# A change to a kernel

A Trainium2 kernel in raw Bass. Each change is traced through the code before it is run; then its result is given, and at the end why.

## The inputs

From the reference program:

~~~python
D_MODEL = 1024
BATCH = 1
SEQ = 256
DEPTH = 2
GRID_W = 64
CTX_LEN = 256
ATT_HEADS = 8
ATT_KV_HEADS = 2
ATT_HEAD_DIM = 64
ATT_GROUP = ATT_HEADS // ATT_KV_HEADS
WINDOW = 128
ATT_BLOCK = 128
ATT_SPAN = ATT_BLOCK + 2 * WINDOW
ROPE_THETA = 10000.0
ML_HEADS = 4
ML_QK_DIM = 64
ML_V_DIM = 128
ML_CHUNK = 64
ML_CONV = 5
GATE_CAP = 15.0
ATT_WIDTH = ATT_HEADS * ATT_HEAD_DIM
ATT_KV_WIDTH = ATT_KV_HEADS * ATT_HEAD_DIM
ML_QK_WIDTH = ML_HEADS * ML_QK_DIM
ML_WIDTH = ML_HEADS * ML_V_DIM
ML_GATES = 4 * ML_HEADS
MIX_WIDTH = ATT_WIDTH + ML_WIDTH
SPLIT_SIZES = (ATT_WIDTH, ATT_KV_WIDTH, ATT_KV_WIDTH, ML_QK_WIDTH, ML_QK_WIDTH, ML_WIDTH, ML_WIDTH, ML_GATES)
IN_WIDTH = ATT_WIDTH + 2 * ATT_KV_WIDTH + 2 * ML_QK_WIDTH + 2 * ML_WIDTH + ML_GATES
FFN_DIM = 2816
N_EXPERTS = 8
TOP_K = 2
EPS = 1e-6
HEAD_DIM = 64
N_MIX_HEADS = D_MODEL // HEAD_DIM
CONV_WIDTH = D_MODEL // 4
CONV_GROUPS = CONV_WIDTH // HEAD_DIM
RET_HEADS = (N_MIX_HEADS - CONV_GROUPS) // 2
def setup_inputs(seed=0):
    out = dict(first_inputs(seed))
    for name, value in second_inputs(seed + 1).items():
        if name != "x":
            out[name + "_2"] = value
    return out
def setup_inputs(seed=0):
    import zlib
    import numpy as np
    out = dict(_drawn_inputs(seed))
    spreads = {}
    factors = {'norm1_g': 3.488,
     'norm2_g': 3.143,
     'conv_b': 7.092,
     'attn_sink': 8.0,
     'g_att': 5.706,
     'g_ml': 7.583,
     'b_router': 8.0,
     'rel_bias_2': 5.198}
    for name, (base, spread) in spreads.items():
        noise = np.random.default_rng([zlib.crc32(name.encode()), seed]).standard_normal(out[name].shape)
        drawn = base * np.exp(spread * noise) if base else spread * noise
        out[name] = jnp.asarray(drawn.astype(out[name].dtype))
    for name, factor in factors.items():
        out[name] = (out[name] * factor).astype(out[name].dtype)
    return out
~~~

## The kernel

This version passes the check below. Parts that the changes do not touch are left out, as marked.

~~~python
import math
import numpy as np
import concourse.bass as bass
from concourse import mybir
from contextlib import ExitStack
F32 = mybir.dt.float32
F32R = mybir.dt.float32r
BF16 = mybir.dt.bfloat16
ALU = mybir.AluOpType
ACT = mybir.ActivationFunctionType
AX = mybir.AxisListType
RING = 4
SLOT = 2048
UNITS = 3
UNIT = 1024
FF = 2816
NF = FF // 128
# ... lines 18 to 21 left out
LN_EPS = 1e-5
# ... lines 23 to 31 left out
    at, out = 0, {}
# ... lines 33 to 42 left out
    at, out = 0, {}
# ... lines 44 to 129 left out
    def up(self, *keys, free=()):
        self.n += 1
        for k in keys:
            self.value[k] = self.n
        for t in free:
            self.value["free", t] = self.n
        return self.sem, 1
# ... lines 137 to 139 left out
    def at(self, *key):
        if self.known:
            return self.sem, self.value[key]
        return self.sem, 0
    def now(self):
        return self.sem, self.n
# ... lines 146 to 148 left out
    def wait_ge(self, sem, value):
        if self.seen.get(id(sem), 0) < value:
            self.seen[id(sem)] = value
            self.e.wait_ge(sem, value)
# ... lines 153 to 170 left out
        for _ in range(min(n, len(todo))):
# ... lines 172 to 398 left out
    for st in steps:
# ... lines 400 to 405 left out
        self.at, self.plan, self.held, self.n = {}, [], [], 0
        self.unit, self.units, self.stage_of, self.first, self.last = {}, [], [], {}, []
        used = SLOT
        stage, stretch = None, 0
        for st in single(steps):
# ... lines 411 to 440 left out
def build(nc, np_cols, nc_cols):
    ctx = ExitStack()
    steps = schedule()
    W = Stream(steps)
    with ctx:
# ... lines 446 to 449 left out
        sums = Signal(sem("sums_done"))
        vec = Signal(sem("vector_done"))
# ... lines 452 to 473 left out
        CB = sb("constb", 384, BF16)
        with nc.sbuf_tensor("XTr", [128, 8 * 512], F32R) as XTr:
            pass
        XT = sb("XT", 8 * 512)
        with nc.sbuf_tensor("HTr", [128, 8 * 512], F32R) as HTr:
            pass
        HT = sb("HT", 8 * 512)
# ... lines 481 to 487 left out
        def share(*tensors):
            with ExitStack() as part:
                return [part.enter_context(nc.sbuf_tensor(n_, [128, w_], d_)) for n_, w_, d_ in tensors]
        CROW, JUNK, arena = share(("CROW", 2048, F32), ("JUNK", 2048, BF16), ("arena", 24432, F32))
        _, _, G0, AS0, HH0, GSH0, GSL0, _, UH0, UL0 = share(
# ... lines 493 to 499 left out
        UH2, UL2, XHt, XLt, arena2 = share(("UH2", UNITS * UNIT, F32R), ("UL2", UNITS * UNIT, F32R),
                                           ("XH", 2048, F32R), ("XL", 2048, F32R), ("arena2", 17700, F32))
        keep = [("k0", UNITS * UNIT, F32R), ("k1", UNITS * UNIT, F32R), ("k2", 2048, F32R), ("k3", 2048, F32R)]
        _, _, _, _, Gh2, Gl2, CV = share(*keep, ("Gh2", NF * 256, F32R), ("Gl2", NF * 256, F32R), ("CV", 2624, F32))
        banks = [ctx.enter_context(nc.psum_tensor(f"bank{i}", [128, 512], F32)) for i in range(8)]
        players, _ = param_layout()
        clay, _ = const_layout()
        n_cs = nc_cols - 2048
        def par(name, i=0, w=1, rows=128):
            o = players[name][0] + i
            return PR[0:rows, o:o + w]
        def con(name, i=0, w=None, rows=128):
            o, full = clay[name]
            w = full if w is None else w
            o += i
            if o >= n_cs:
                return CD[0:rows, o - n_cs:o - n_cs + w]
            return CS[0:rows, o:o + w]
        def view(t, off, *dims):
            n = 1
            for d in dims:
                n *= d
            a = t[:, off:off + n]
            if len(dims) == 1:
                return a
            names = "abcd"[:len(dims)]
            return a.rearrange(f"p ({' '.join(names)}) -> p {' '.join(names)}",
                               **{names[i]: dims[i] for i in range(len(dims))})
        X = view(XT, 0, 8, 512)
        H = view(HT, 0, 8, 512)
        xs = slice(256, 512)
# ... lines 531 to 536 left out
        IB, WM0, WM1 = CB[:, 0:128], CB[:, 128:256], CB[:, 256:384]
# ... lines 538 to 556 left out
        DEN, HRT, EMT = view(TOK, 8, 8, 4), view(TOK, 40, 4, 4), view(TOK, 56, 4, 8)
# ... lines 558 to 599 left out
        LT = H[0:8, 0, 0:256]
        rt = view(small, 16, 13, 2, 8)
        oh1, oh2, v1, v2, tm, l2, wv, cw, sel, pos = (rt[:, i] for i in range(10))
        wr = view(PR, players["wr"][0], 8, 8)
        SIZE = small[0:1, 240:241]
# ... lines 605 to 610 stand in the diff
        RG = view(arena2, 3072, 3, 256)
        MQ = view(arena2, 3840, 3, 256)
        MK = view(arena2, 4608, 6, 256)
        MV = view(arena2, 6144, 2, 384)
        CBb = view(arena2, 6912, 2, 256)
        CC = view(arena2, 7424, 2, 256)
        ZC = view(arena2, 7936, 2, 260)
        TMP2 = view(arena2, 8456, 2, 256)
        RO = view(arena2, 8968, 3, 256)
        PB2 = view(arena2, 9736, 3, 256)
        PT2 = view(arena2, 10504, 4, 2, 128)
        SWR2 = view(arena2, 11528, 6, 2, 256)
        TK = view(arena2, 14600, 3, 256)
        SS = view(arena2, 15368, 3, 256)
        RR = view(arena2, 15368, 3, 256)
# ... lines 626 to 632 left out
        def wap(piece, c=0, w=None):
            n, off, full = W.at[piece]
            o = (n % RING) * SLOT + off + c
            return ring[:, o:o + (full if w is None else w)]
        def loaded(piece):
            n = W.at[piece][0]
            return s_ring[n % RING], 16 * (n // RING + 1)
        def unit(piece):
            u = W.unit[piece]
# ... lines 642 to 654 left out
        bank, holder, prior = {}, {}, {}
# ... lines 656 to 662 left out
                if ("free", prior[tile]) in signal.value:
                    w.wait_ge(*signal.at("free", prior[tile]))
# ... lines 665 to 671 left out
        def psum(tile):
            return banks[bank.get(tile, 0)]
# ... lines 674 to 688 left out
        def tensor_program(e):
            w = Lane(e)
            def mm(out, lhsT, rhs, start, stop):
                return e.matmul(out, lhsT, rhs, start=start, stop=stop, skip_group_check=True)
# ... lines 693 to 698 stand in the diff
                    w.wait_ge(*lo_ready.at(u))
                for k in range(8):
                    w.wait_ge(*ready(k))
                    c = slice(128 * k, 128 * k + 128)
# ... lines 703 to 708 left out
            def moments(tile, nblk, nt, src):
                b = take(w, tile)
                for k in range(0, nblk, 2):
                    w.wait_ge(*pool.at("pair", tile, k))
                    for t in range(nt):
                        i = mm(b[:, t:t + 1], src(k)[:, 128 * t:128 * t + 128], con("one", 0, 1), k == 0 and t == 0,
# ... lines 715 to 719 left out
                b = psum(("wide", tile)) if taken else take(w, ("wide", tile))
# ... lines 721 to 723 left out
                i.then_inc(*sums.up(("wide", tile)))
                if not held:
                    give(("wide", tile))
            def spread_root(tile, nt, fill=0):
                b = take(w, ("wide", tile))
                idle(b, fill)
                w.wait_ge(*act.at("root", tile))
                everywhere(tile, 0, range(nt), taken=True)
# ... lines 732 to 750 left out
            def by_halves(st, tile, dst, hi, lo, ready):
                pieces = st[2]
                done = 0
                for n_, p in enumerate(pieces):
                    u, wh, wl = unit(p[0])
                    w.wait_ge(*lo_ready.at(u))
                    for j in range(len(p[3])):
# ... lines 758 to 760 left out
                        first, last_ = k == 0, n_ == len(pieces) - 1 and j == len(p[3]) - 1
# ... lines 762 to 880 left out
            def down_part(k, m):
                _, wh, wl = unit(("f2", k))
# ... lines 883 to 891 left out
                for k, at in ((0, pool.at("added", tile, 5)), (3, act.at("square", tile, 6)), (1, act.at("square", tile, 7))):
# ... lines 893 to 937 left out
                        tile = ("st", l, p, d, max(j, l))
# ... lines 939 to 1057 left out
            def up_unit(st, wide):
                _, e_, j, w_i, q, pieces = st
# ... lines 1060 to 1090 left out
            def down_unit(st, wide):
                _, e_, k, pieces = st
# ... lines 1093 to 1185 left out
            def out_block(l, ms, ks, keys=()):
                us = [unit(("wo2", l, k)) for k in ks]
                for u, _, _ in us:
                    w.wait_ge(*lo_ready.at(u))
                for m in ms:
                    dst = psum(("wo2", l, m // 2))[:, 256 * (m % 2):256 * (m % 2) + 256]
# ... lines 1192 to 1195 left out
                        i = mm(dst, wl[:, c], CATh[:, k, :], False, k == CAT_ORDER[-1])
                if keys:
                    i.then_inc(*sums.up(*keys))
            def norm(l, n):
# ... lines 1200 to 1221 stand in the diff
                if kind == "silu":
                    w.wait_ge(*pool.at("ones1"))
                    w.wait_ge(s_load[5], 16)
                    for j in range(4):
# ... lines 1226 to 1239 left out
                elif kind == "first_stats":
                    tile = ("stat", 0, "n1g")
                    b = take(w, tile)
                    w.wait_ge(*vec.at("added", tile, 7))
                    for t in range(4):
                        i = mm(b[:, t:t + 1], H[:, 0, 128 * t:128 * t + 128], con("one", 0, 1), True, True)
                    i.then_inc(*sums.up(tile))
                    give(tile)
                elif kind == "first_root":
                    spread_root(("stat", 0, "n1g"), 4)
# ... lines 1250 to 1346 left out
                elif kind == "vm":
                    _, l, part, tb = st
# ... lines 1349 to 1411 left out
                elif kind == "f2" and l < NF - 2:
                    k = l
                    u, _, _ = unit(("f2", k))
# ... lines 1415 to 1446 left out
                        w.wait_ge(*act.at("square", tile, k))
# ... lines 1448 to 1494 left out
        def scalar_program(e):
# ... lines 1496 to 1500 left out
            def apply(out, in_, func, bias=0.0, scale=1.0):
                return e.activation(out, in_, func, bias=bias, scale=scale)
            def split_high(now, ahead=UNITS + 1):
                stage = W.stage_of[now]
                while done_hi[0] < min(now + ahead, W.last[now]):
                    u, hi, _ = unit(W.units[done_hi[0]])
                    w.wait_ge(*loaded(W.units[u]))
                    if u - W.first[stage] >= UNITS:
                        w.wait_ge(*sums.at("unit", u - UNITS))
                    copy(hi, wap(W.units[u])).then_inc(*hi_ready.up((u,)))
                    done_hi[0] += 1
            def squares(tile, src, SQ, n, nblk, ready, before=None, bufs=4):
# ... lines 1513 to 1518 left out
                    apply(SQ[:, k % bufs, 0:n], src(k), ACT.Square).then_inc(*act.up(("square", tile, k)))
# ... lines 1520 to 1523 left out
                        w.wait_ge(*pool.at("added", tile, k - 3))
                    apply(SQ[:, 1 + (k - 1) % 3 if k else 0, 0:n], src(k), ACT.Square).then_inc(*act.up(("square", tile, k)))
            def root(tile, nt):
                w.wait_ge(*vec.at("recip", tile))
                apply(TOK[:, 0:nt], TOK[:, 0:nt], ACT.Sqrt).then_inc(*act.up(("root", tile)))
            def modulated(what, l, shift, name, t0, parts=False):
                for k in range(8):
                    w.wait_ge(*vec.at(what + "m", l, k))
                    for c, (u, v) in ((0, (256, 512)), (1, (0, 256))):
                        if u >= t0:
                            apply(H[:, k, u:v], H[:, k, u:v], ACT.Identity, bias=MD(l)[:, 8 * shift + k, c:c + 1],
                                  scale=MSV(l, name)[:, k, c:c + 1]).then_inc(*act.up((what, l, k)))
                    if parts:
                        w.wait_ge(*act.now())
                        copy(HH[:, k, :], H[:, k, :]).then_inc(*act.up(("hh", k)))
# ... lines 1539 to 1541 left out
            def attend(l, i):
# ... lines 1543 to 1554 left out
                if i < n_t:
# ... lines 1556 to 1563 left out
                    apply(col[:, 3:4], par(f"sink{l}", h), ACT.Exp, bias=col[:, 2:3]).then_inc(*act.up(("sink", l, i)))
            def beside(l, name):
                t0 = 256 * l
                lf = LF[0:4, :, :]
                if name == "convs":
                    for j in range(4):
# ... lines 1570 to 1573 left out
                        if j < 2:
                            apply(QM[:, j, lo:512], cv[:, j, lo:512], ACT.Silu, bias=bias).then_inc(*act.up(("convs", l)))
# ... lines 1576 to 1584 left out
                elif name == "lf_exp":
                    w.wait_ge(*act.at("g", l, 3))
                    apply(lf, lf, ACT.Exp, scale=-1.0).then_inc(*act.up(("lf_exp", l)))
                elif name == "lf_ln":
                    w.wait_ge(*act.at("lf_exp", l))
                    apply(lf, lf, ACT.Ln, bias=1.0).then_inc(*act.up(("lf_ln", l)))
                elif name == "em":
                    w.wait_ge(*vec.at("bcmx", l))
                    apply(BC[0:4, :, :], BC[0:4, :, :], ACT.Exp, scale=-1.0).then_inc(*act.up(("em", l)))
                elif name == "since_exp":
                    w.wait_ge(*vec.at("since", l))
                    apply(SINCE[0:4, :, :], SINCE[0:4, :, :], ACT.Exp).then_inc(*act.up(("since", l)))
                elif name == "kw_exp":
                    w.wait_ge(*vec.at("kw", l))
                    apply(KW, KW, ACT.Exp).then_inc(*act.up(("kw", l)))
                    apply(DECAY, DECAY, ACT.Exp).then_inc(*act.up(("decay", l)))
            def memory(l):
                t0 = 256 * l
                stat = ("stat", l, "att")
                def first_of(h):
                    g = 2 * h
                    w.wait_ge(*vec.at("den", l, g))
                    for t in range(2 * l, 4):
                        tile = ("num", l, g, t // 2)
                        apply(NT[:, t, 128 * h:128 * h + 128], psum(tile)[:, 129 * (t % 2):129 * (t % 2) + 128], ACT.Identity,
                              scale=DEN[:, g, t:t + 1]).then_inc(*act.up(("first", l, h), free=[tile]))
                def square_of(h):
# ... lines 1612 to 1614 left out
                    for t in range(2 * l, 4):
                        e.activation(HS[:, h % 2, 128 * t:128 * t + 128], NT[:, t, 128 * h:128 * h + 128], ACT.Square, bias=0.0,
                                     scale=1.0, accum_out=HRT[:, h, t:t + 1]).then_inc(*act.up(("hs", l, h)))
# ... lines 1618 to 1633 left out
                    tile = ("st", l, p, d, l)
# ... lines 1635 to 1670 left out
            def sized(part, wide):
                for st in part:
# ... lines 1673 to 1675 left out
                    elif kind == "gate":
# ... lines 1677 to 1681 left out
                        halves(wide, lambda h: apply(ASE[:, h, 0:cw_], psum(("ab", e_, j, h))[:, 0:cw_], ACT.Silu)).then_inc(
# ... lines 1683 to 1693 left out
                    elif kind == "down_end":
# ... lines 1695 to 1698 left out
                        for i in (2, 3, 0, 1) if wide else (0, 1):
                            done = apply(YSh[:, i // 2, 512 * (i % 2):512 * (i % 2) + 512], psum(("yb", e_, i))[:, :],
                                         ACT.Identity, scale=SI[:, e_, i // 2, 0:1])
# ... lines 1702 to 1705 left out
            def attend2(l, i):
# ... lines 1707 to 1714 left out
                if i < 12:
# ... lines 1716 to 1721 left out
                    e.activation(PB2[:, i % 3, 0:nk], SS[:, i % 3, 0:nk], ACT.Exp, bias=col[:, 2:3], scale=1.0,
                                 accum_out=col[:, 4:5]).then_inc(*act.up(("exp2", l, i)))
                if i >= 4:
                    h, qb = tiles2[i - 4]
                    if qb and h % 2:
# ... lines 1727 to 1738 stand in the diff
                    apply(X[:, k, xs] if end else XH[:, k, :], X[:, k, xs], ACT.Identity, bias=par(f"l{n + 1}b{l}", k)).then_inc(
                        *act.up(("normed", l, n, k) if end else ("xh",) + nxt + (k,)))
                for k in range(0 if end else 8):
                    w.wait_ge(*vec.at("xl", *nxt, k))
                    apply(X[:, k, xs], X[:, k, xs], ACT.Identity,
                          bias=par(f"l{n + 1}b{l}", k)).then_inc(*act.up(("normed", l, n, k)))
# ... lines 1745 to 1748 left out
            for st in steps:
                kind, l = st[0], st[1] if len(st) > 1 else None
                if kind == "silu":
                    apply(view(small, 0, 16), par("cond", 0, 16), ACT.Silu).then_inc(*act.up(("cond",)))
                    for j in range(4):
                        tile = ("crow", j)
                        w.wait_ge(*sums.at(*tile))
                        apply(CROW[:, 512 * j:512 * j + 512], psum(tile)[:, :], ACT.Silu).then_inc(
# ... lines 1757 to 1766 left out
                elif kind == "first_squares":
                    squares(("stat", 0, "n1g"), lambda k: X[:, k, :], H, 512, 8, lambda k: (s_load[2 if k < 4 else 8], 16), bufs=8)
                elif kind == "root":
# ... lines 1770 to 1781 left out
                elif kind == "evict":
# ... lines 1783 to 1792 left out
                    elif what == "gate":
                        w.wait_ge(*vec.at("bg", l))
                        w.wait_ge(*sums.at(*tile))
                        apply(GR[0:16, :], b[0:16, :], ACT.Tanh, bias=bg,
                              scale=1.0 / 15.0).then_inc(*act.up(tile, free=[tile]))
# ... lines 1798 to 1819 left out
                elif kind == "vm":
                    _, l, part, tb = st
# ... lines 1822 to 1827 left out
                elif kind == "gate_out":
                    t0 = 256 * l
                    for m in range(4):
                        w.wait_ge(*act.at("om", l, m))
                        apply(OM[:, m, t0:512], OM[:, m, t0:512], ACT.Sigmoid).then_inc(*act.up(("sig", l, m)))
# ... lines 1833 to 1858 left out
                elif kind == "ffn_gate":
# ... lines 1860 to 1863 left out
                    apply(AS[:, m % 2, :], psum(("f1", m))[:, :], ACT.Silu).then_inc(*act.up(("silu", m), free=[("f1", m)]))
# ... lines 1865 to 1873 left out
                elif kind == "route":
# ... lines 1875 to 1888 left out
                    apply(wv[:, :, 1:2], wv[:, :, 0:1], ACT.Exp).then_inc(*act.up(("ratio",)))
# ... lines 1890 to 1894 left out
                elif kind == "second":
                    act.note(("bar", "second"))
                    w.wait_ge(*sums.at("unit", W.first["second"] - 1))
                    split_high(W.first["second"], UNITS)
                    tile = ("stat", "second")
                    for k in range(8):
# ... lines 1901 to 1905 left out
                        apply(SQ2[:, (k + 1) % 6, :], X[:, k, xs], ACT.Square).then_inc(*act.up(("square", tile, k)))
                    root(tile, 2)
# ... lines 1908 to 1910 left out
                    for k in range(8):
                        w.wait_ge(*vec.at("fin", k))
                        copy(XH[:, k, :], X[:, k, xs]).then_inc(*act.up(("xh", 0, "in", k)))
                elif kind == "evict2":
                    tile = st[1]
                    what, l, m = tile
                    b = psum(tile)[:, 0:256]
                    if what == "rq":
# ... lines 1919 to 1924 stand in the diff
                    elif what == "cb":
                        evict(tile, CBb[:, m, :], b)
                    elif what == "cc":
                        evict(tile, CC[:, m, :], b)
                elif kind == "ret_out":
# ... lines 1930 to 1933 left out
                elif kind == "deviations":
                    for hp in range(3):
                        w.wait_ge(*vec.at("hm", l, hp))
                        apply(RR[:, hp, :], RO[:, hp, :], ACT.Square).then_inc(*act.up(("rr", l, hp)))
                elif kind == "roots":
# ... lines 1939 to 1946 stand in the diff
                    m = st[2]
                    i = m % 2
                    b = psum(("u", l, m))
                    w.wait_ge(*sums.at("u3", l, m))
                    w.wait_ge(*pool.at("pad", l))
# ... lines 1952 to 1955 left out
                    apply(AC_[:, i, :], AC_[:, i, :], ACT.Gelu).then_inc(*act.up(("gelu", l, m)))
# ... lines 1957 to 1959 left out
            for half in range(2):
                ks = slice(4 * half, 4 * half + 4)
                w.wait_ge(*act.at("normed", 1, 1, 4 * half + 3))
                e.dma_start(out_v[:, ks, :], X[:, ks, xs]).then_inc(s_out, 16)
            w.wait_ge(s_out, 32)
        def vector_program(e):
# ... lines 1966 to 1969 left out
            def tt(out, a, b, op):
                return e.tensor_tensor(out, a, b, op)
# ... lines 1972 to 1975 left out
            def stt(out, a, s, b, op0, op1):
                return e.scalar_tensor_tensor(out=out, in0=a, scalar=s, in1=b, op0=op0, op1=op1)
            def split_low(now, ahead=UNITS + 1):
                while done_lo[0] < min(now + ahead, W.last[now]):
                    u, hi, lo = unit(W.units[done_lo[0]])
                    w.wait_ge(*hi_ready.at(u))
                    tt(lo, wap(W.units[u]), hi.bitcast(F32), ALU.subtract).then_inc(*lo_ready.up((u,)))
                    done_lo[0] += 1
            def inverse(tile, nt, scale, eps):
                r = TOK[:, 0:nt]
                w.wait_ge(*sums.at(*tile))
                ts(r, psum(tile)[:, 0:nt], scale, eps, ALU.mult, ALU.add).then_inc(*vec.up(("eps", tile), free=[tile]))
                w.wait_ge(*vec.now())
                e.reciprocal(r, r).then_inc(*vec.up(("recip", tile)))
            def normalised(what, l, t0, ks=range(8)):
# ... lines 1991 to 1993 left out
                for k in ks:
                    tt(H[:, k, t0:512], X[:, k, t0:512], psum(wide)[:, 0:n], ALU.mult).then_inc(
# ... lines 1996 to 2001 left out
            def pump(l, m):
                piece = ("pump", l, m)
                w.wait_ge(*loaded(piece))
                for c in range(2):
# ... lines 2006 to 2008 left out
                    e.tensor_tensor_reduce(out=JUNK[:, 1024 * c:1024 * c + 1024], in0=wap(piece), in1=crow[:, c, :],
                                           scale=1.0, scalar=0.0, op0=ALU.mult, op1=ALU.add,
# ... lines 2011 to 2025 left out
            def largest(s, col, scale, sink, key, free=()):
                e.tensor_reduce(col[:, 0:1], s, AX.X, ALU.max).then_inc(*vec.up(key))
                w.wait_ge(*vec.now())
                if sink is not None:
                    ts(col[:, 1:2], col[:, 0:1], scale, sink, ALU.mult, ALU.max).then_inc(*vec.up(key))
                    w.wait_ge(*vec.now())
                    ts(col[:, 2:3], col[:, 1:2], -1.0, None, ALU.mult).then_inc(*vec.up(key))
                else:
                    ts(col[:, 2:3], col[:, 0:1], -scale, None, ALU.mult).then_inc(*vec.up(key))
# ... lines 2035 to 2061 left out
            def beside(l, name):
                t0 = 256 * l
                if name[:4] == "conv" and name != "convs":
# ... lines 2065 to 2069 left out
                    for i in range(5):
# ... lines 2071 to 2073 left out
                        else:
                            w.wait_ge(*vec.now())
                            stt(dst, src[:, s0:2, i:i + 256], c_, dst, ALU.mult, ALU.add).then_inc(*vec.up(("conv", l, j)))
# ... lines 2077 to 2095 left out
                elif name == "u":
                    w.wait_ge(*vec.at("bc2", l))
                    tt(LF[0:4, :, :], ROW[0:4, :, :], BC[0:4, :, :], ALU.subtract).then_inc(*vec.up(("u", l)))
# ... lines 2099 to 2126 left out
                elif name == "since":
                    w.wait_ge(*vec.at("nm", l))
                    w.wait_ge(*pool.at("since", l))
                    for d in range(2):
                        for j in range(1, 4):
                            t = ORDER[d][j]
                            c = end_column(l, d, ORDER[d][j - 1])
                            if t >= 2 * l:
                                ts(SINCE[0:4, d, 128 * t:128 * t + 128], MX[0:4, d, 128 * t:128 * t + 128], MX[0:4, d, c:c + 1],
                                   None, ALU.subtract).then_inc(*vec.up(("since", l)))
# ... lines 2137 to 2151 left out
            def memory(l):
# ... lines 2153 to 2184 left out
                def scaled(h):
# ... lines 2186 to 2217 left out
                        tile = ("st", l, p, d, j)
# ... lines 2219 to 2271 left out
            def route():
# ... lines 2273 to 2284 left out
                def top(src, oneh, val, key):
                    w.wait_ge(*vec.now())
                    e.tensor_reduce(val[:, :, 0:1], src, AX.X, ALU.max).then_inc(*vec.up(key))
# ... lines 2288 to 2292 left out
                    e.tensor_reduce(val[:, :, 1:2], tm, AX.X, ALU.max).then_inc(*vec.up(key))
# ... lines 2294 to 2297 left out
                stt(l2, oh1, -3.0e38, LG, ALU.mult, ALU.add).then_inc(*vec.up(("rest",)))
# ... lines 2299 to 2301 left out
                tt(wv[:, :, 0:1], v2[:, :, 0:1], v1[:, :, 0:1], ALU.subtract).then_inc(*vec.up(("gap",)))
                for tb in range(2):
                    for hf in range(2):
                        w.wait_ge(*act.at("htok", tb, hf))
                        low = HTl[:, 4 * tb + 2 * hf:4 * tb + 2 * hf + 2, 0:256]
                        tt(low, psum(("htok", tb, hf))[:, :].rearrange("p (b c) -> p b c", b=2),
                           HTh[:, tb, 512 * hf:512 * hf + 512].bitcast(F32).rearrange("p (b c) -> p b c", b=2),
                           ALU.subtract).then_inc(*vec.up(("htok", tb, hf), free=[("htok", tb, hf)]))
# ... lines 2310 to 2315 left out
                e.tensor_reduce(SIZE, psum(("places",))[0:1, 16:24], AX.X, ALU.max).then_inc(*vec.up(("most",), free=[("places",)]))
# ... lines 2317 to 2319 left out
                ts(wv[:, :, 2:3], wv[:, :, 1:2], 1.0, None, ALU.add).then_inc(*vec.up(("one",)))
# ... lines 2321 to 2346 left out
            def picked(e_):
                for i in range(4):
                    w.wait_ge(*act.at("hgh", e_, i))
                    src = psum(("pick", e_, i))[:, :].rearrange("p (d n) -> p d n", d=2)
                    tt(HGl[:, 2 * i:2 * i + 2, :], src, HGh[:, 2 * i:2 * i + 2, :].bitcast(F32),
                       ALU.subtract).then_inc(*vec.up(("hg", e_, i), free=[("pick", e_, i)]))
# ... lines 2353 to 2356 left out
            def sized(part, wide):
                for st in part:
# ... lines 2359 to 2407 left out
                    elif kind == "spread":
                        for q in range(4):
# ... lines 2410 to 2414 left out
                            elif e_ == 7:
                                w.wait_ge(*sums.at(*tile))
                                for m in (2 * q, 2 * q + 1):
                                    w.wait_ge(*vec.at("so far", m))
                                    stt(X[:, m, xs], src[:, m % 2, :], MD(1)[:, 40 + m, 0:1], X[:, m, xs], ALU.mult,
# ... lines 2420 to 2424 left out
            def attend2(l, i):
# ... lines 2426 to 2430 left out
                if i < 12:
# ... lines 2432 to 2436 left out
                    stt(SS[:, i % 3, 0:nk], psum(("sc2", l, i))[:, 0:nk], 0.125, BI[:, h, 256 - nk:256], ALU.mult,
# ... lines 2438 to 2440 left out
                if i >= 4:
                    h, qb = tiles2[i - 4]
                    if qb and h % 2:
                        tile = ("av2", l, h // 2)
                        k = 3 + h // 2
                        w.wait_ge(*act.at("ch", l, k))
                        tt(CATl[:, k, :], psum(tile)[:, 0:256], CATh[:, k, :].bitcast(F32), ALU.subtract).then_inc(
                            *vec.up(("cl", l, k), free=[tile]))
            def low_parts(nxt, j):
# ... lines 2450 to 2472 stand in the diff
                        stt(XL[:, j, :], X[:, j, xs], par(f"l{n + 1}b{l}", j), XH[:, j, :].bitcast(F32), ALU.add,
                            ALU.subtract).then_inc(*vec.up(("xl",) + nxt + (j,)))
                if not end:
                    split_low(W.first["ahead", l, n], UNITS)
            w.wait_ge(s_load[0], 16)
            for st in steps:
# ... lines 2479 to 2481 left out
                elif kind == "inverse":
                    inverse(("stat", 0, "n1g"), 4, 1.0 / 1024.0, EPS)
# ... lines 2484 to 2488 left out
                elif kind == "first_sums":
                    tile = ("stat", 0, "n1g")
                    for k in range(1, 8):
                        w.wait_ge(*act.at("square", tile, k))
                        if k > 1:
                            w.wait_ge(*vec.now())
                        tt(H[:, 0, :], H[:, 0, :], H[:, k, :], ALU.add).then_inc(*vec.up(("added", tile, k)))
                elif kind == "turned" and l:
                    w.wait_ge(*sums.at("turned"))
                    tt(MD(0)[:, 8:16, :], psum(("turned",))[:, 0:16].rearrange("p (m c) -> p m c", c=2),
                       par("bmod0", 8, 8).unsqueeze(2).to_broadcast([128, 8, 2]),
# ... lines 2500 to 2506 left out
                elif kind == "rope":
                    m = st[2]
                    if (l, m) == (0, 0):
# ... lines 2510 to 2512 left out
                        e.tensor_copy(CB[:, :], bstage).then_inc(*vec.up(("masks",)))
# ... lines 2514 to 2527 left out
                elif kind == "evict" and st[1][0] == "gate":
                    l = st[1][1]
                    ts(bg, par(f"bg{l}", 0, 1, 16), 1.0 / 15.0, None, ALU.mult).then_inc(*vec.up(("bg", l)))
# ... lines 2531 to 2534 left out
                elif kind == "vm":
                    _, l, part, tb = st
# ... lines 2537 to 2544 left out
                elif kind == "ffn":
# ... lines 2546 to 2550 left out
                    for k in range(10):
                        if k < 8:
                            tt(H[:, k, :], X[:, k, :], psum(wide)[:, :], ALU.mult).then_inc(*vec.up(("n2m", 0, k), free=[wide]))
                        if k >= 2:
                            w.wait_ge(*act.at("hh", k - 2))
                            tt(HL[:, k - 2, :], H[:, k - 2, :], HH[:, k - 2, :].bitcast(F32),
                               ALU.subtract).then_inc(*vec.up(("hl", k - 2)))
# ... lines 2558 to 2560 left out
                elif kind == "ffn_gate":
# ... lines 2562 to 2565 left out
                    if m == NF - 2:
                        w.wait_ge(*act.at("stage", 0))
                        tt(GSL[:, 0, :], G[:, 0, :], GSH[:, 0, :].bitcast(F32), ALU.subtract).then_inc(*vec.up(("stage", 0)))
# ... lines 2569 to 2574 left out
                    if 4 <= m < 10:
                        h = m - 4
                        e.tensor_copy(rb[0:32, :], par("rel", h, 1, 32).to_broadcast([32, 128])).then_inc(*vec.up(("rel", h)))
# ... lines 2578 to 2581 left out
                elif kind == "f2":
                    k = l
                    if k + 1 < NF:
                        w.wait_ge(*act.at("stage", k + 1))
                        gh, gl = staged(k + 1)
                        tt(gl, G[:, k + 1, :], gh.bitcast(F32), ALU.subtract).then_inc(*vec.up(("stage", k + 1)))
# ... lines 2588 to 2629 left out
                elif kind == "evict2":
# ... lines 2631 to 2640 left out
                                *vec.up(tile, free=[tile]))
                    elif what == "z":
                        w.wait_ge(*sums.at(*tile))
                        w.wait_ge(*act.at("cc", l, m))
                        w.wait_ge(*pool.at("clear2", l, 2))
# ... lines 2646 to 2652 stand in the diff
                            *vec.up(tile, free=[tile]))
                elif kind == "conv2":
                    for j in range(2):
                        y = TMP2[:, j, :]
                        w.wait_ge(*vec.at("z", l, j))
                        ts(y, ZC[:, j, 0:256], par(f"cw2{l}", 3 * j), None, ALU.mult).then_inc(*vec.up(("zc", l, j)))
                        for i in range(1, 3):
                            w.wait_ge(*vec.now())
                            stt(y, ZC[:, j, i:i + 256], par(f"cw2{l}", 3 * j + i), y, ALU.mult,
# ... lines 2662 to 2665 left out
                elif kind == "ret":
# ... lines 2667 to 2671 left out
                    stt(SWR2[:, h, s, lo:256], psum(tile)[:, lo:256], 0.125, con("dec", 256 * h, 256 - lo), ALU.mult,
# ... lines 2673 to 2675 left out
                elif kind == "means":
                    for hp in range(3):
                        w.wait_ge(*sums.at("hm", l, hp))
                        tt(RO[:, hp, :], RO[:, hp, :], psum(("hm", l, hp))[:, 0:256], ALU.subtract).then_inc(
                            *vec.up(("hm", l, hp), free=[("hm", l, hp)]))
                elif kind == "deviations":
                    for hp in range(3):
                        w.wait_ge(*sums.at("hv", l, hp))
                        ts(RR[:, hp, :], psum(("hv", l, hp))[:, 0:256], LN_EPS, None, ALU.add).then_inc(
# ... lines 2685 to 2704 left out
                elif kind == "join":
                    k = st[2]
                    w.wait_ge(*act.at("ch", l, k))
                    tt(CATl[:, k, :], TMP2[:, k - 6, :] if k >= 6 else RO[:, k, :], CATh[:, k, :].bitcast(F32),
                       ALU.subtract).then_inc(*vec.up(("cl", l, k)))
                elif kind == "wo2_end":
                    for p in range(4):
                        tile = ("wo2", l, p)
# ... lines 2713 to 2716 left out
                        stt(x2, x2, ALPHA, psum(tile)[:, :].rearrange("p (m n) -> p m n", m=2), ALU.mult, ALU.add).then_inc(
                            *vec.up(("wo2", l, 2 * p), ("wo2", l, 2 * p + 1), free=[tile]))
                elif kind == "norm":
                    norm(l, st[2])
                elif kind == "gate2":
# ... lines 2722 to 2726 left out
                    ts(y, AP_[:, i, 0:256], par(f"fcw{l}", 3 * m), None, ALU.mult).then_inc(*vec.up(("conv2", l, m)))
                    for j in range(1, 3):
                        w.wait_ge(*vec.now())
                        stt(y, AP_[:, i, j:j + 256], par(f"fcw{l}", 3 * m + j), y, ALU.mult,
# ... lines 2731 to 2734 left out
                    tt(Gl2[:, m, :], y, Gh2[:, m, :].bitcast(F32), ALU.subtract).then_inc(*vec.up(("gl2", l, m)))
        def gpsimd_program(e):
# ... lines 2737 to 2739 left out
            def pairs(tile, SQ, n, nblk, bufs=4):
                for k in range(0, nblk, 2):
                    w.wait_ge(*act.at("square", tile, k + 1))
                    sq = SQ[:, k % bufs, 0:n]
                    e.tensor_tensor(sq, sq, SQ[:, (k + 1) % bufs, 0:n], ALU.add).then_inc(*pool.up(("pair", tile, k)))
            def blocks(l, n, prev, last):
                for k in range(1, last + 1):
                    w.wait_ge(*vec.at(prev, l, k))
                    if k > 1:
# ... lines 2749 to 2754 stand in the diff
                    if k > 1:
                        w.wait_ge(*pool.at("added", tile, k - 1))
                    e.tensor_tensor(SQ[:, 0, 0:n], SQ[:, 0, 0:n], SQ[:, 1 + (k - 1) % 3, 0:n], ALU.add).then_inc(
                        *pool.up(("added", tile, k)))
            for st in single(steps):
# ... lines 2760 to 2770 left out
                elif kind == "wo2_end":
                    blocks(l, 0, "wo2", 5)
                elif kind == "evict2" and l[0] == "d2" and l[2] == 7:
                    blocks(l[1], 1, "d2", 6)
# ... lines 2775 to 2796 left out
                elif kind == "block2":
                    if l:
                        w.wait_ge(*sums.at("d2", 0, 7))
# ... lines 2800 to 2808 left out
        def sync_program(e):
            w = Lane(e)
            e.dma_start(crow1.rearrange("p (c k) -> p c k", c=2), r_in.unsqueeze(0)).then_inc(s_load[5], 16)
            for n in range(W.n):
                if n >= RING:
                    for kind, name in W.held[n - RING]:
                        if kind in SPLITS:
                            w.wait_ge(*lo_ready.at(W.unit[name]))
# ... lines 2817 to 2837 left out
        def _(e):
            tensor_program(e)
        @block.vector
        def _(e):
            vector_program(e)
        @block.scalar
        def _(e):
            scalar_program(e)
        @block.gpsimd
        def _(e):
            gpsimd_program(e)
        @block.sync
        def _(e):
# ... lines 2851 to 2888 left out
    I = {k: np.ascontiguousarray(v) for k, v in inputs.items()}
# ... lines 2890 to 2904 left out
~~~

## The check

Each version is built for the chip and then run in the instruction-level simulator with its race detector on. The run must end, and the outputs must be finite and agree with the reference within bounds. A version can fail by a data race, a semaphore race, a deadlock, NaN or inf, wrong values, a read of memory that it has not written, or a refusal by the build. The simulator fills memory that was never written with NaN and refuses most reads of bytes that still belong to an earlier tile.

## Change 1, to the kernel above

~~~diff
--- before.py
+++ after.py
@@ -605,6 +605,8 @@
         XH, XL = view(XHt, 0, 8, 256), view(XLt, 0, 8, 256)
         SQ2 = view(arena2, 16136, 6, 256)
         XS = view(arena2, 16136, 256)
+        SQL = view(arena2, 14088, 8, 256)
+        M2, RN = view(arena2, 16392, 256), view(arena2, 16648, 256)
         RQ = view(arena2, 0, 3, 256)
         RK = view(arena2, 768, 6, 256)
         RV = view(arena2, 2304, 2, 384)
@@ -693,6 +695,9 @@
             def idle(b, n):
                 for _ in range(n):
                     mm(b[:, 0:384], IB, CB[:, 0:384], True, True)
+            def still(b, n):
+                for _ in range(n):
+                    mm(b[:, 256:512], IB, CB[:, 0:256], True, True)
             def side_by_side(st, dsts, starts, hi, lo, ready):
                 us = [unit(p[0]) for p in st[2]]
                 for u, _, _ in us:
@@ -1200,22 +1205,30 @@
                 prev, added = ("wo2", 5) if n == 0 else ("d2", 6)
                 tile = ("var", l, n)
                 mean, b = take(w, ("mean", l, n)), take(w, tile)
+                if n == 0:
+                    w.wait_ge(*act.at("square", l, n, 5))
+                    for k in (4, 5):
+                        mm(b[:, 0:256], con("M1024"), SQL[:, k, :], k == 4, False)
                 w.wait_ge(*pool.at("blocks", l, n, added))
                 mm(mean[:, 0:256], con("M1024"), XS, True, False)
-                idle(b, 4)
+                if n == 1:
+                    w.wait_ge(*pool.at("squares", l, n, added))
+                    mm(b[:, 0:256], con("M1024"), SQL[:, 0, :], True, False)
+                still(b, 3)
                 for k in range(added + 1, 8):
                     w.wait_ge(*vec.at(prev, l, k))
                     op = mm(mean[:, 0:256], con("M1024"), X[:, k, xs], False, k == 7)
                 op.then_inc(*sums.up(("mean", l, n)))
                 give(("mean", l, n))
-                idle(b, 8)
-                for k in range(8):
-                    w.wait_ge(*act.at("var", l, n, k))
-                    for t in range(2):
-                        op = mm(b[:, t:t + 1], H[:, k, 128 * t:128 * t + 128], con("one", 0, 1), k == 0 and t == 0, k == 7)
+                w.wait_ge(*act.at("square", l, n, 7))
+                for k in range(added + 1, 8):
+                    op = mm(b[:, 0:256], con("M1024"), SQL[:, k, :], False, n == 1)
+                if n == 0:
+                    w.wait_ge(*pool.at("squares", l, n, 3))
+                    for k in range(2):
+                        op = mm(b[:, 0:256], con("M1024"), SQL[:, k, :], False, k == 1)
                 op.then_inc(*sums.up(tile))
                 give(tile)
-                spread_root(tile, 2, 5)
             counts = []
             for st in steps:
                 kind, l = st[0], st[1] if len(st) > 1 else None
@@ -1727,12 +1740,26 @@
                         tile = ("av2", l, h // 2)
                         w.wait_ge(*sums.at(*tile))
                         copy(CATh[:, 3 + h // 2, :], psum(tile)[:, 0:256]).then_inc(*act.up(("ch", l, 3 + h // 2)))
+            def square_blocks(l, n, k0, k1):
+                prev = ("wo2", "d2")[n]
+                w.wait_ge(*vec.at(prev, l, k1 - 1))
+                apply(SQL[:, k0:k1, :], X[:, k0:k1, xs], ACT.Square).then_inc(
+                    *act.up(*[("square", l, n, k) for k in range(k0, k1)]))
             def norm(l, n):
-                for k in range(8):
-                    w.wait_ge(*vec.at("centred", l, n, k))
-                    apply(H[:, k, 0:256], X[:, k, xs], ACT.Square).then_inc(*act.up(("var", l, n, k)))
-                root(("var", l, n), 2)
                 end = l == 1 and n == 1
+                if not end:
+                    split_high(W.first["ahead", l, n], n + 1)
+                square_blocks(l, n, 6 if n == 0 else 7, 8)
+                w.wait_ge(*sums.at("mean", l, n))
+                apply(M2, psum(("mean", l, n))[:, 0:256], ACT.Square).then_inc(*act.up(("mean squared", l, n), free=[("mean", l, n)]))
+                if n == 0:
+                    split_high(W.first["ahead", l, n], 2)
+                w.wait_ge(*vec.at("variance", l, n))
+                apply(RN, RN, ACT.Ln).then_inc(*act.up(("ln", l, n)))
+                w.wait_ge(*act.now())
+                apply(RN, RN, ACT.Exp, scale=-0.5).then_inc(*act.up(("rn", l, n)))
+                if not end:
+                    split_high(W.first["ahead", l, n], UNITS)
                 nxt = (l, "mid") if n == 0 else (l + 1, "in")
                 for k in range(8):
                     w.wait_ge(*vec.at("scaled", l, n, k))
@@ -1919,6 +1946,8 @@
                         evict(tile, RQ[:, m, :], b)
                     elif what == "rk":
                         evict(tile, TK[:, m, :], b)
+                    elif what == "d2" and m:
+                        square_blocks(l, 1, m - 1, m)
                     elif what == "rg":
                         w.wait_ge(*sums.at(*tile))
                         apply(RG[:, m, :], b, ACT.Silu).then_inc(*act.up(tile, free=[tile]))
@@ -1939,8 +1968,9 @@
                     for hp in range(3):
                         w.wait_ge(*vec.at("hv", l, hp))
                         apply(RR[:, hp, :], RR[:, hp, :], ACT.Sqrt).then_inc(*act.up(("hv", l, hp)))
-                elif kind == "ahead" and st != ("ahead", 1, 1):
-                    split_high(W.first[st], UNITS)
+                elif kind == "wo2_end":
+                    for p in range(3):
+                        square_blocks(l, 0, 2 * p, 2 * p + 2)
                 elif kind == "norm":
                     norm(l, st[2])
                 elif kind == "gate2":
@@ -2450,23 +2480,29 @@
                 w.wait_ge(*act.at("xh", *nxt, j))
                 tt(XL[:, j, :], X[:, j, xs], XH[:, j, :].bitcast(F32), ALU.subtract).then_inc(*vec.up(("xl",) + nxt + (j,)))
             def norm(l, n):
-                mean, wide = ("mean", l, n), ("wide", ("var", l, n))
-                w.wait_ge(*sums.at(*mean))
-                for k in range(8):
-                    tt(X[:, k, xs], X[:, k, xs], psum(mean)[:, 0:256], ALU.subtract).then_inc(
-                        *vec.up(("centred", l, n, k), free=[mean]))
+                mean, var = ("mean", l, n), ("var", l, n)
                 end = l == 1 and n == 1
-                if not end:
+                def centre(k0, k1):
+                    for k in range(k0, k1):
+                        w.wait_ge(*act.at("square", l, n, k))
+                        tt(X[:, k, xs], X[:, k, xs], psum(mean)[:, 0:256], ALU.subtract).then_inc(
+                            *vec.up(("centred", l, n, k), free=[mean]))
+                if n == 0:
                     split_low(W.first["ahead", l, n], 1)
-                inverse(("var", l, n), 2, 1.0 / 1024.0, LN_EPS)
-                if not end:
-                    split_low(W.first["ahead", l, n], 2)
-                w.wait_ge(*sums.at(*wide))
+                w.wait_ge(*act.at("mean squared", l, n))
+                early = 4 if n == 0 else 1
+                centre(0, early)
+                w.wait_ge(*sums.at(*var))
+                stt(RN, psum(var)[:, 0:256], LN_EPS, M2, ALU.add, ALU.subtract).then_inc(*vec.up(("variance", l, n), free=[var]))
+                centre(early, 8)
+                w.wait_ge(*act.at("rn", l, n))
                 nxt = (l, "mid") if n == 0 else (l + 1, "in")
                 for k in range(10):
                     if k < 8:
-                        stt(X[:, k, xs], X[:, k, xs], par(f"l{n + 1}g{l}", k), psum(wide)[:, 0:256], ALU.mult,
-                            ALU.mult).then_inc(*vec.up(("scaled", l, n, k), free=[wide]))
+                        stt(X[:, k, xs], X[:, k, xs], par(f"l{n + 1}g{l}", k), RN, ALU.mult,
+                            ALU.mult).then_inc(*vec.up(("scaled", l, n, k)))
+                    if k == 1 and not end:
+                        split_low(W.first["ahead", l, n], 2)
                     if k >= 2 and not end:
                         j = k - 2
                         w.wait_ge(*act.at("xh", *nxt, j))
@@ -2646,7 +2682,7 @@
                         tt(ZC[:, m, 2:258], CC[:, m, :], b[:, 0:256], ALU.mult).then_inc(*vec.up(tile, free=[tile]))
                     elif what == "d2":
                         if m == 7 and not l:
-                            split_low(W.first["ahead", l, 1], 1)
+                            split_low(W.first["ahead", l, 1], 2)
                         w.wait_ge(*sums.at(*tile))
                         w.wait_ge(*act.at("normed", l, 0, m))
                         stt(X[:, m, xs], X[:, m, xs], ALPHA, b[:, 0:256], ALU.mult, ALU.add).then_inc(
@@ -2749,6 +2785,14 @@
                         w.wait_ge(*pool.at("blocks", l, n, k - 1))
                     e.tensor_tensor(XS, XS if k > 1 else X[:, 0, xs], X[:, k, xs], ALU.add).then_inc(
                         *pool.up(("blocks", l, n, k)))
+                    if n:
+                        w.wait_ge(*act.at("square", l, n, k))
+                        if k > 1:
+                            w.wait_ge(*pool.at("squares", l, n, k - 1))
+                        e.tensor_tensor(SQL[:, 0, :], SQL[:, 0, :], SQL[:, k, :], ALU.add).then_inc(*pool.up(("squares", l, n, k)))
+                if n == 0:
+                    w.wait_ge(*act.at("square", l, n, 3))
+                    e.tensor_tensor(SQL[:, 0:2, :], SQL[:, 0:2, :], SQL[:, 2:4, :], ALU.add).then_inc(*pool.up(("squares", l, n, 3)))
             def running_sum(tile, n, SQ=SQ1):
                 for k in range(1, 6):
                     w.wait_ge(*act.at("square", tile, k))
~~~

### Trace

1. The hunks in order.
 - Views: adds `SQL` (arena2 14088, 8×256), `M2` (16392) and `RN` (16648).
 - Tensor helper: adds `still`, writing `b[:, 256:512]` with start True.
 - Tensor `norm`: variance now comes from `SQL` through `M1024` into `b[:, 0:256]`; `spread_root` goes.
 - Scalar: adds `square_blocks`, and `norm` computes mean squared, Ln and Exp. `evict2` "d2" and `wo2_end` square blocks. The `ahead` branch is removed.
 - Vector `norm`: `M2`, `RN`, `centre`, and shifted `split_low` calls. At d2 m==7 the count goes from 1 to 2.
 - GpSimd `blocks`: adds sums of squares over `SQL`.

2. Space and aliasing. `SQL` spans 14088 to 16136. `SWR2` begins at 11528 and holds 3072 elements, so it ends at 14600, and `SQL[0:2]` covers its last head. `SQL[2:5]` is `TK` and `SQL[5:8]` is `SS`/`RR`. `XS` is 16136 to 16392, `M2` 16392 to 16648 and `RN` 16648 to 16904, below 17700. Are old readers finished before the squares? For n=0 the first square waits on `vec.at("wo2", l, 1)`, which follows the output matmuls over all of CATh/CATl, and these consume the attention and retention results. The placement of `AP_` and `AC_` is left out, so overlap with them cannot be settled.

3. Squares for n=0. Scalar at `wo2_end` runs p=0,1,2, writing blocks 0-1, 2-3 and 4-5 after vec `wo2` 1, 3 and 5. `norm` then writes 6-7 after `wo2` 7. GpSimd waits for square 3, then adds `SQL[2:4]` into `SQL[0:2]`, signalling `("squares", l, 0, 3)`. Tensor waits for square 5 before 4 and 5, for square 7 before 6 and 7, and for that pool signal before 0 and 1. Every SBUF read of `SQL` has a writer and a wait.

4. Squares for n=1. `evict2` at m=1 gives block 0, m=7 gives block 6, and `norm` gives block 7. GpSimd at k=1 waits for square 1, whose in-order scalar count also covers square 0. It waits on its own previous addition for k=2..6. Tensor waits `("squares", l, 1, 6)`, then reads `SQL[0]` and finally `SQL[7]`. The data is complete in SBUF.

5. Could the new waits form a cycle? At d2 m==7 vector needs the first two `ahead` units in high form. Scalar at d2 m=7 needs only vec d2 6, then `norm` does `split_high(..., n + 1)` = 2 before `square_blocks(l, 1, 7, 8)`. For n=0 scalar splits 1 before it waits on the mean, and vector wants 1. The remaining units are split up to `UNITS` before scalar waits for `scaled`, while vector asks for 2 at k=1 and 3 at the end. No cycle shows. Slot reuse inside `unit` is left out.

6. X overwritten while being squared? `centre` waits `act.at("square", l, n, k)` before each subtraction. Mean also has to have been formed, and `("mean squared")` follows `sums.at("mean")`, which follows `XS`. This also puts scalar's read of the mean bank ahead of vector's read of the same bank. `RN` goes from vector's write to scalar's Ln, then `act.now()`, then Exp, then vector's wait on `rn`. The new `stt` has one PSUM input and one SBUF tensor, which is legal. The GpSimd additions are all in SBUF.

7. The PSUM group of the variance, n=0. The first matmuls are `mm(b[:, 0:256], con("M1024"), SQL[:, k, :], k == 4, False)`: k=4 with start True, k=5 adds. After `XS` goes into the other bank, `still(b, 3)` executes `mm(b[:, 256:512], IB, CB[:, 0:256], True, True)` three times, in `b`'s bank. Columns 256 to 511 are disjoint from 0 to 255, but is that enough? The Trainium skill's "PSUM — Partial Sum Buffer" says a start matmul clears written-bits over the whole 2 KiB bank in every quadrant it writes, leaving data in place. `still` writes 128 partitions, so all bits of columns 0 to 255 are cleared too.

8. Next, k=6 arrives with start False and finds clear bits, so it overwrites the partial sum of blocks 4 and 5. Blocks 7, 0+2 and 1+3 then add to it. The bank ends with six of eight blocks' squares over 1024. Nothing restores blocks 4 and 5.

9. Does the passing code contradict bank-wide clearing in the simulator? The removed loop ran `idle(b, 8)` over `b[:, 0:384]`, setting the bit of column 1. It then used start only at `k == 0 and t == 0`, with t=1 at k=0 started False. That gave a correct column 1 only if the start on column 0 cleared column 1's bit. So the old version relied on bank-wide clearing, and the new one is harmed by it. `skip_group_check=True` also indicates no group-check objection here.

10. The same for n=1: `SQL[0]`, holding the sum of blocks 0 to 6, goes in with start True. `still(b, 3)` clears its bits, then k=7 with start False overwrites. Only block 7's squares remain, about one eighth of the mean square.

11. NaN or finite? Vector forms `RN = var + LN_EPS - M2`. With six eighths or one eighth of the mean square, the difference stays positive unless the squared feature mean exceeds that share. A mean over 1024 varied features should be small beside it. Ln then gets a positive argument, and `RN` comes out roughly 1.15 times too large for n=0 and about 2.8 times for n=1. The last norm of layer 1 feeds the output directly, so no later normalisation hides this.

12. Weighing. Steps 7 to 10 give a loss certain on every schedule, since all these matmuls are in tensor program order. The other places show ordering waits, with hidden slot and `AP_` placement as smaller risks. NaN from a negative variance is the lesser alternative. The forecast is finite but wrong outputs.

Verdict before the run: it gives wrong values (chance of passing: 4 in 100).

### Result

The version failed with a data race.

~~~text
RaceCondition: Single-core race (core 0)
READ(XT) without proper synchronization with prior op WRITE(XT) which is DVE instruction #2429, but this READ is only synchronized with DVE instructions through #2428.
Prior Instruction I-28111 : DVE TensorTensor out=[dt.float32@XT_set+768:[[4096, 128], [1, 256]]] in=[dt.float32@XT_set+768:[[4096, 128], [1, 256]], dt.float32@bank2_set:[[512, 128], [1, 256]]] op=AluOpType.subtract  update:S[vector_done]++1
Current Instruction I-28120 : DVE TensorScalarPtr out=[dt.float32@XT_set+768:[[4096, 128], [1, 256]]] in=[dt.float32@XT_set+768:[[4096, 128], [1, 256]], dt.float32@params_set+128:[[520, 128], [1, 1]], dt.float32@arena2_set+16648:[[17700, 128], [1, 256]]] op0=AluOpType.mult reverse0=False op1=AluOpType.mult reverse1=False apply_transpose=False is_tensor_scalar_addr=False is_scalar_tensor_tensor=True is_tensor_tensor_scan=False negate_second_output=False  update:S[vector_done]++1
~~~

## Trying a fix

The message names two vector instructions on XT offset 768, block 1: the subtraction in `centre` (#2429) and the scaling `stt` that reads `RN` at arena2 16648. With n=1, `early` is 1, so the variance is #2428 and block 1 is centred after it. Waiting on `rn` proves vector completion only through the variance. The change removed `inverse` and the wait on `wide`, which had followed all centring. Each scaling needs its own block's `centred` count; a wait there keeps the split centring. For n=0 the variance covers blocks 0 to 3, and the `xh` waits cover 4 to 7; with `end` true no `xh` wait exists, so blocks 1 to 7 are exposed. Steps 7 to 10 found a separate fault, mended too: `still` must not start a group in the variance bank.

~~~diff
--- before.py
+++ after.py
@@ -698,5 +698,5 @@
             def still(b, n):
                 for _ in range(n):
-                    mm(b[:, 256:512], IB, CB[:, 0:256], True, True)
+                    mm(b[:, 256:512], IB, CB[:, 0:256], False, False)
             def side_by_side(st, dsts, starts, hi, lo, ready):
                 us = [unit(p[0]) for p in st[2]]
@@ -2500,4 +2500,5 @@
                 for k in range(10):
                     if k < 8:
+                        w.wait_ge(*vec.at("centred", l, n, k))
                         stt(X[:, k, xs], X[:, k, xs], par(f"l{n + 1}g{l}", k), RN, ALU.mult,
                             ALU.mult).then_inc(*vec.up(("scaled", l, n, k)))
~~~

Each scaling now waits for its own block's centring, already issued earlier on the same engine, so no cycle arises. The variance group's start precedes `still` for both values of n; without a start, `still` touches only columns 256 to 511, which nobody reads, and leaves the partial sums' written-bits set. No space changes. What remains is a later race hidden by the first, likely around left-out views, or the precision of the mean-square formula; neither shows in printed lines. Chance of passing: 83 in 100.

The patched version passed the check.

The run confirms that both edits together pass the check; it was not run on a chip. The per-block `centred` wait supplies the missing order, and the split centring stays. What it gives up is a scaling issued before its own block's centring is complete. `still` keeps its three matmuls but no longer starts a group. No run tested either hunk alone, so the harm of the old start flags is argued, not shown. The try leaves out layer 0 with n=1: there the first `xh` wait comes after the scaling of block 2, so blocks 1 and 2 are exposed as well. For n=0 every block was already covered, so the added wait is not needed there.

## Why change 1 failed

The deciding rule comes from the message: for the checker, program order on one engine does not order a read after a write; the reader needs an explicit drain or a wait that counts the write, directly or through another engine that had waited for it. Before the change, `inverse` held `w.wait_ge(*vec.now())` after all eight centrings, and that wait covered every block.

The second fault has its own rule, from the Trainium skill's page "PSUM — Partial Sum Buffer": a start clears the written-bits of the whole bank in the quadrants it writes. Between a group's start and its last addition, another start in that bank and those quadrants turns the next addition there into an overwrite when its columns are disjoint.

On a chip, seven vector operations lie between the pair. The Vector engine page measured that one intervening operation removes the stale read, while noting that AWS's compiler still wants a semaphore. This race is therefore likely only the checker's objection; not run.

The trace in hindsight. Step 6 is where the race was missed, though the waits it lists are real. It followed "`RN` goes from vector's write to scalar's Ln" and checked `centre` against the squares, but never asked what orders `centre(early, 8)` before the scaling that reads the same X blocks. Step 12 is false where it says "The other places show ordering waits". The printed code shows `variance` incremented before that call and no `vec` wait after it. Step 1 listed `centre` and the shifted `split_low` calls, but not the waits that went with `inverse`.

Steps 7 to 10 name a second fault, which the first message neither confirms nor refutes: the race stops the run before outputs are compared. By the PSUM page the reasoning holds, and the fault would also do harm on a chip (not run). The patched version drops the start flag in `still` and passes, which agrees with those steps but does not test them alone. The shares of six eighths and one eighth recount correctly, but the forecast of step 12, finite but wrong outputs, was not met, because the race stopped the run first.

To carry over. When a step is removed or moved between two operations of one engine on one buffer, list the waits it held, and compare the semaphore value behind each remaining wait with the issue position of the last write to each block.
